# A change to a kernel

A Trainium2 kernel in Tile. Each change is traced through the code before it is run; then its result is given, and at the end why.

## The inputs

From the reference program:

~~~python
D_MODEL = 1024
BATCH = 1
SEQ = 2048
DEPTH = 1
DEC_BATCH = 8
DEC_SEQ = 16
PAST_LEN = 512
CHUNK = 64
M_HEADS = 4
M_HEAD_DIM = 128
M_WIDTH = M_HEADS * M_HEAD_DIM
A_Q_HEADS = 8
A_KV_HEADS = 2
A_HEAD_DIM = 64
A_GROUP = A_Q_HEADS // A_KV_HEADS
A_WIDTH = A_Q_HEADS * A_HEAD_DIM
KV_WIDTH = A_KV_HEADS * A_HEAD_DIM
MIX_WIDTH = M_WIDTH + A_WIDTH
IN_WIDTH = 4 * M_WIDTH + 2 * M_HEADS + A_WIDTH + 2 * KV_WIDTH
WINDOW = 128
WIN_CHUNKS = WINDOW // CHUNK
ROPE_THETA = 10000.0
D_FF = 2816
UP_WIDTH = 2 * D_FF
CONV_W = 3
LN_EPS = 1e-5
DEEPNORM_ALPHA = (2 * DEPTH) ** 0.25
DEEPNORM_BETA = (8 * DEPTH) ** -0.25
kernel_name = 'hybrid_mlstm_swa_convffn_stream_step'
_drawn_inputs = setup_inputs
def setup_inputs(seed: int = 0) -> dict:
    key = jax.random.key(seed)
    ks = jax.random.split(key, 24)
    def nrm(k, shape, scale):
        return jax.random.normal(k, shape, jnp.float32) * scale
    return {
        'x_prompt': nrm(ks[0], (BATCH, SEQ, D_MODEL), 1.0),
        'x_sample': nrm(ks[1], (DEC_BATCH, DEC_SEQ, D_MODEL), 1.0),
        'state_mlstm_C': nrm(ks[2], (DEPTH, DEC_BATCH, M_HEADS, M_HEAD_DIM, M_HEAD_DIM), 0.3),
        'state_mlstm_n': nrm(ks[3], (DEPTH, DEC_BATCH, M_HEADS, M_HEAD_DIM), 0.3),
        'state_mlstm_m': nrm(ks[4], (DEPTH, DEC_BATCH, M_HEADS), 1.0),
        'cache_swa_k': nrm(ks[5], (DEPTH, DEC_BATCH, WINDOW, A_KV_HEADS, A_HEAD_DIM), 1.0),
        'cache_swa_v': nrm(ks[6], (DEPTH, DEC_BATCH, WINDOW, A_KV_HEADS, A_HEAD_DIM), 1.0),
        'state_conv': nrm(ks[7], (DEPTH, DEC_BATCH, CONV_W - 1, UP_WIDTH), 1.0),
        'w_in': nrm(ks[8], (DEPTH, D_MODEL, IN_WIDTH), D_MODEL ** -0.5),
        'b_igate': nrm(ks[9], (DEPTH, M_HEADS), 0.1),
        'b_fgate': jnp.linspace(3.0, 6.0, M_HEADS, dtype=jnp.float32)[None, :] + nrm(ks[10], (DEPTH, M_HEADS), 0.1),
        'g_mlstm_norm': 1.0 + nrm(ks[11], (DEPTH, M_WIDTH), 0.02),
        'attn_sinks': nrm(ks[12], (DEPTH, A_Q_HEADS), 0.5),
        'w_out': nrm(ks[13], (DEPTH, MIX_WIDTH, D_MODEL), MIX_WIDTH ** -0.5 * DEEPNORM_BETA),
        'ln1_g': 1.0 + nrm(ks[14], (DEPTH, D_MODEL), 0.02),
        'ln1_b': nrm(ks[15], (DEPTH, D_MODEL), 0.02),
        'w_up': nrm(ks[16], (DEPTH, D_MODEL, UP_WIDTH), D_MODEL ** -0.5),
        'w_conv': nrm(ks[17], (DEPTH, CONV_W, UP_WIDTH), CONV_W ** -0.5),
        'b_conv': nrm(ks[18], (DEPTH, UP_WIDTH), 0.02),
        'w_down': nrm(ks[19], (DEPTH, D_FF, D_MODEL), D_FF ** -0.5 * DEEPNORM_BETA),
        'ln2_g': 1.0 + nrm(ks[20], (DEPTH, D_MODEL), 0.02),
        'ln2_b': nrm(ks[21], (DEPTH, D_MODEL), 0.02),
    }
def setup_inputs(seed=0):
    import zlib
    import numpy as np
    out = dict(_drawn_inputs(seed))
    spreads = {}
    factors = {'g_mlstm_norm': 21.665,
     'attn_sinks': 200.0,
     'ln1_g': 2.758,
     'ln1_b': 2.75,
     'b_conv': 6.948,
     'ln2_g': 25.864,
     'ln2_b': 24.016,
     'cache_swa_k': 6.852,
     'cache_swa_v': 5.457}
    for name, (base, spread) in spreads.items():
        noise = np.random.default_rng([zlib.crc32(name.encode()), seed]).standard_normal(out[name].shape)
        drawn = base * np.exp(spread * noise) if base else spread * noise
        out[name] = __import__('jax').numpy.asarray(drawn.astype(out[name].dtype))
    for name, factor in factors.items():
        out[name] = (out[name] * factor).astype(out[name].dtype)
    return out
~~~

## The kernel

This version passes the check below. Parts that the changes do not touch are left out, as marked.

~~~python
from contextlib import ExitStack
import numpy as np
import concourse.bass as bass
import concourse.tile as tile
from concourse import mybir
F32 = mybir.dt.float32
F32R = mybir.dt.float32r
AF = mybir.ActivationFunctionType
ALU = mybir.AluOpType
AX = mybir.AxisListType
P = 128
D = 1024
KD = D // P
SEQ = 2048
DB = 8
DS = 16
NPT = SEQ // P
NT = NPT + 1
TOK = NT * P
MH = 4
FF = 2816
NFF = FF // P
NUP = 2 * NFF
EPS = 1e-5
ALPHA = 2.0 ** 0.25
KSCALE = float(np.float32(128.0 ** -0.5))
NEG = -1e30
RING = 3
XBUFS = 10
BLOCKS = [[16, 0, 1], [2, 3, 4, 5], [6, 7, 8, 9], [10, 11, 12, 13], [14, 15]]
FBLOCKS = [[0, 1, 2, 3, 4, 5], [6, 7, 8, 9, 10, 11], [12, 13, 14, 15, 16]]
ORDER = ((0, 6), (0, 2), (0, 5), (1, 1), (0, 3), (1, 7), (0, 4))
SUMS = (6, 5, 7, 3)
AHEAD = 6
NK2 = NFF // 2
DORDER = (1, 2, 4, 6, 5, 3, 7)
DLAST = (1, 2, 4, 6, 5, 7, 3)
DUNITS = [range(k, min(k + 2, NK2)) for k in range(0, NK2, 2)]
def _consts():
# ... lines 40 to 42 left out
    c["mcau"] = np.where(l[:, None] <= l[None, :], 0.0, NEG).astype(np.float32)
    c["mblk"] = np.where((l[:, None] <= l[None, :]) & (l[:, None] // DS == l[None, :] // DS), 0.0, NEG).astype(np.float32)
    ch = l[:, None] // 64
    kc = l[None, :] // 64
    own = np.where(kc <= ch, 0.0, NEG)
    prev = np.where(kc >= ch, 0.0, NEG)
    c["mswa"] = np.stack([np.concatenate([prev, own], 1), np.concatenate([own, prev], 1)], 1).astype(np.float32)
    half = 32
    inv = (np.float32(10000.0) ** (-np.arange(half, dtype=np.float32) / np.float32(half))).astype(np.float32)
    pos = np.concatenate([np.arange(SEQ), 512 + np.tile(np.arange(DS), DB)]).astype(np.float32)
    ang = (pos[:, None] * inv[None, :]).astype(np.float32)
    rp = np.stack([np.cos(ang), np.sin(ang)], 1).astype(np.float32)
    c["rope"] = rp.reshape(NT, P, 2, half).transpose(1, 0, 2, 3)
    d4 = np.zeros((MH, MH, P), np.float32)
    for h in range(MH):
        d4[h, h] = 1.0
    c["delta"] = -d4
    oz = np.zeros((100, P), np.float32)
    oz[0:4] = 1.0
    oz[96:100] = 1.0
    c["onesz"] = oz
    dz = np.zeros((100, MH, P), np.float32)
    dz[32:36] = d4
    dz[64:68] = d4
    c["deltaz"] = dz
    segs = np.ones((MH, P), np.float32)
    segs[:, ::DS] = 0.0
    rst = np.zeros((MH, P), np.float32)
    rst[:, ::DS] = -3e38
    c["seg"] = np.stack([np.zeros((MH, P), np.float32), segs, rst], 1)
    return c
def _layout(i):
    f = lambda n: np.asarray(i[n], dtype=np.float32)
    a = dict(_consts())
    x = np.concatenate([f("x_prompt")[0], f("x_sample").reshape(P, D)], 0)
    a["x"] = x.reshape(NT, P, D)
    xo = np.concatenate([x[SEQ:], x[:SEQ]], 0)
    a["xT"] = xo.T.reshape(KD, P, TOK).transpose(1, 0, 2)
    w = f("w_in")[0]
    a["wqk"] = w[:, :1024].reshape(KD, P, 8, P).transpose(2, 1, 0, 3)
    qa = w[:, 2056:2568].reshape(D, 2, 4, 64).transpose(0, 2, 1, 3).reshape(D, 512)
    tm = np.stack([w[:, 1024:1536], w[:, 1536:2048], qa], 0)
    a["wtm"] = tm.reshape(3, 4, 2, P, 512).transpose(0, 1, 3, 2, 4)
    w4 = np.concatenate([w[:, 2052:2056], w[:, 2048:2052], w[:, 2568:2824]], 1)
    a["wg"] = w4.reshape(4, 2, P, 264).transpose(0, 2, 1, 3)
    wo = f("w_out")[0]
    wa = wo[512:].reshape(2, 4, 64, D).transpose(1, 0, 2, 3).reshape(512, D)
    wo = np.concatenate([wo[:512], wa], 0)
    a["wo"] = wo.reshape(4, 2, P, 2, 512).transpose(3, 0, 2, 1, 4)
    a["wup"] = f("w_up")[0].reshape(KD, P, NUP, P).transpose(2, 1, 0, 3)
    a["wdn"] = f("w_down")[0].reshape(NFF, P, D)
    a["cw"] = np.concatenate([f("w_conv")[0].reshape(3, NUP, P), f("b_conv")[0].reshape(1, NUP, P)], 0).transpose(2, 1, 0)
    a["sconv"] = f("state_conv")[0].reshape(DB, 2, NUP, P).transpose(3, 2, 0, 1)
    a["kcT"] = f("cache_swa_k")[0].reshape(DB, P, P).transpose(2, 0, 1)
    a["vc"] = f("cache_swa_v")[0].reshape(DB, P, P).transpose(1, 0, 2)
    c0 = f("state_mlstm_C")[0].transpose(2, 1, 0, 3)
    n0 = f("state_mlstm_n")[0].transpose(2, 1, 0)[..., None]
    a["cn0"] = np.concatenate([c0, n0], -1)
    a["m0"] = f("state_mlstm_m")[0].T
    gb = np.concatenate([f("b_fgate")[0], f("b_igate")[0]])
    a["gb"] = np.broadcast_to(gb, (P, 8))
    a["gm"] = f("g_mlstm_norm")
    sk = f("attn_sinks")[0].reshape(2, 4)
    a["sink"] = np.broadcast_to(sk.reshape(8), (P, 8))
    a["sinkx"] = np.repeat(sk.reshape(8), DS).reshape(P, 1)
    for n in ("ln1_g", "ln1_b", "ln2_g", "ln2_b"):
        a[n] = f(n)
    return {n: np.ascontiguousarray(v, dtype=np.float32) for n, v in a.items()}
OUTS = {
    "y": (NT, P, D),
    "cn_p": (P, MH, 129), "m_p": (MH, 1), "kv_p": (P, 256), "conv_p": (P, NUP, 2),
    "cn_s": (P, MH, DB, 129), "m_s": (MH, DB), "kv_s": (P, 256), "conv_s": (P, NUP, DB, 2),
}
def _results(r):
    C = np.ascontiguousarray
# ... lines 118 to 131 left out
    def __init__(self, p):
        self.t = 0.0
        self.done = {"m": -1, "a": -1, "s": False}
        self.p = p
        p.chains = self
        self.live = [[p.t_sample(), 0.0], [p.m_chain(), 0.0], [p.a_chain(), 0.0]]
    def step(self, c):
        r = next(c[0], None)
        if r is None:
            self.live.remove(c)
            return
        self.t += r[0]
        c[1] = self.t + r[1]
    def weave(self, dense):
        for cost in dense:
            self.t += cost
            for c in list(self.live):
                if c[1] <= self.t:
                    self.step(c)
    def ready(self, t):
        return self.done["s"] if t == NPT else min(self.done["m"], self.done["a"]) >= t
    def drain(self):
        while self.live:
            self.step(self.live[0])
    def until(self, t):
        while not self.ready(t):
            self.step(min(self.live, key=lambda c: c[1]))
class Prog:
    def __init__(self, tc, a):
        self.tc, self.nc, self.a = tc, tc.nc, a
    def pool(self, name, bufs=1, space=None, **kw):
        if space is not None:
            kw["space"] = space
        return self.tc.tile_pool(name=name, bufs=bufs, **kw)
    def split(self, hi, lo, src):
        nc = self.nc
        nc.scalar.copy(hi, src)
        nc.vector.tensor_sub(lo, src, hi.bitcast(F32))
    def mm3(self, out, ah, al, bh, bl, start, stop):
        mm = self.nc.tensor.matmul
        mm(out, ah, bh, start=start, stop=False)
        mm(out, ah, bl, start=False, stop=False)
        mm(out, al, bh, start=False, stop=stop)
    def run(self):
        PS = bass.MemoryType.PSUM
        nb = len(BLOCKS)
        with ExitStack() as es:
            def enter(*a, **k):
                cm = self.pool(*a, **k)
                return cm.__enter__(), cm
# ... lines 182 to 235 left out
    def setup(self):
        nc, a, cp, dp = self.nc, self.a, self.cp, self.dp
        self.ident = cp.tile([P, P], F32, name="ident")
        self.eps = cp.tile([P, 1], F32, name="eps")
        nc.vector.memset(self.eps, EPS)
        self.mhalf = cp.tile([P, 8], F32, name="mhalf")
        nc.vector.memset(self.mhalf, -0.5)
        self.zqk = [dp.tile([8, P, P * len(b)], F32, name=f"zqk{i}") for i, b in enumerate(BLOCKS)]
        self.zv = [dp.tile([P, 512], F32, name=f"zv{t}") for t in range(NT)]
        self.zog = [dp.tile([P, 512], F32, name=f"zog{t}") for t in range(NT)]
        self.zqa = [dp.tile([P, 512], F32, name=f"zqa{t}") for t in range(NT)]
        self.zkv = [dp.tile([P, 256], F32, name=f"zkv{t}") for t in range(NT)]
        self.zmix = [dp.tile([KD, P, P * len(b)], F32, name=f"zmix{i}") for i, b in enumerate(BLOCKS)]
        self.zh = [dp.tile([P, D], F32, name=f"zh{t}") for t in range(NT)]
        self.zw = [dp.tile([4, P, 1024], F32, name=f"zw{j}") for j in range(NFF)]
        self.zc = [dp.tile([P, 2, len(FBLOCKS[0]) * P], F32, name=f"zc{j}") for j in range(NFF)]
        self.zt = dp.tile([2, NK2, P, D], F32, name="zt")
        self.zf = [dp.tile([NFF, P, len(b) * P], F32, name=f"zf{i}") for i, b in enumerate(FBLOCKS)]
    def w_split(self, src, s0, s1, parts=1, pool=None):
        wp, n = self.wp, s0 * s1
        raw = wp.tile([P, 1024], F32, name="wraw", tag="wraw", bufs=4)
        if pool is None:
            hi = wp.tile([P, 1024], F32R, name="whi", tag="whi", bufs=5)
            lo = wp.tile([P, 1024], F32R, name="wlo", tag="wlo", bufs=5)
        else:
            hi = pool.tile([P, 1024], F32R, name="dhi", tag="dhi", bufs=3)
            lo = pool.tile([P, 1024], F32R, name="dlo", tag="dlo", bufs=3)
# ... lines 263 to 268 left out
    def w_specs(self):
        a = self.a
        specs = []
        for _ in BLOCKS:
            specs += [(a["wqk"][u], KD, P) for u in range(8)]
            specs += [(a["wg"][u], 2, 264) for u in range(4)]
            specs += [(a["wtm"][g, u], 2, 512) for g in range(3) for u in range(4)]
        for _ in BLOCKS:
            specs += [(a["wo"][h, u], 2, 512) for h in range(2) for u in range(4)]
        return specs
    def unit(self, i):
        while len(self.units) <= min(i, len(self.specs) - 1):
            self.units.append(self.w_split(*self.specs[len(self.units)], parts=1 if self.units else 4))
        return self.units[i] if i < len(self.units) else None
    def x_slice(self, b, k):
        nc, nb = self.nc, len(BLOCKS)
        W = len(BLOCKS[b % nb]) * P
        if b == 0 and k % 2:
            raw = self.wp.tile([P, 1024], F32, name="xraw", tag="wraw", bufs=4)
        else:
            raw = self.xp.tile([P, 512], F32, name="xraw", tag="xraw", bufs=3)
# ... lines 290 to 297 left out
        h = self.xp.tile([P, 512], F32R, name="xh", tag="xh", bufs=XBUFS)
        l = self.xp.tile([P, 512], F32R, name="xl", tag="xl", bufs=XBUFS)
# ... lines 300 to 302 left out
    def group(self, b, tiles, u0, N, last):
# ... lines 304 to 308 left out
        for r in rounds:
            ps = {i: self.dps.tile([P, 512], F32, name="dps", tag="dps") for i in r}
# ... lines 311 to 323 left out
    def i_block(self, b):
        nc = self.nc
        tiles = BLOCKS[b]
        n = len(tiles)
        W = n * P
# ... lines 329 to 334 left out
        for ft in range(8):
# ... lines 336 to 340 left out
            ps = self.dps.tile([P, 512], F32, name="dps", tag="dps")
# ... lines 342 to 350 left out
        self.gates[b] = ip_g = self.tp.tile([P, 4, 8], F32, name="gates", tag="gates", bufs=2)
# ... lines 352 to 374 left out
    def with_sums(self, b, dense):
        mine = range(max(4 * b - 4, 0), min(4 * b, NK2))
        for i, cost in enumerate(dense):
            yield cost
            if i % 16 == 8 and i // 48 < len(mine):
                self.d_sums(mine[i // 48], i // 16 % 3)
    def d_sums(self, k, step):
        nc, V = self.nc, self.nc.vector
        if step == 0:
            self.txy = x, y = [self.mp.tile([P, D], F32, name=n, tag=n, bufs=1) for n in ("tx", "ty")]
# ... lines 385 to 397 left out
    def rope(self, ps, nh, t, dst):
        nc, ip = self.nc, self.mp
        src = ps.rearrange("p (h s d) -> p h s d", h=nh, s=2)
        cos = self.ropet[:, t, 0:1, :].rearrange("p (a o) d -> p a o d", a=1).to_broadcast([P, nh, 2, 32])
        sin = self.ropet[:, t, 1:2, :].rearrange("p (a o) d -> p a o d", a=1).to_broadcast([P, nh, 2, 32])
        B = ip.tile([P, 512], F32, name="rb", tag="rb", bufs=1)
        A = self.zev()
# ... lines 405 to 410 left out
    def zev(self):
        return self.mp.tile([P, 512], F32, name="zev", tag="zev", bufs=3)
    def i_setup(self):
        nc, a, ip = self.nc, self.a, self.mp
        self.ropet = ip.tile([P, NT, 2, 32], F32, name="ropet", tag="ropet", bufs=1)
        nc.sync.dma_start(self.ropet, a["rope"])
        self.gm = ip.tile([P, 512], F32, name="gm", tag="gm", bufs=1)
        nc.sync.dma_start(self.gm, a["gm"].to_broadcast([P, 512]))
        nc.vector.tensor_scalar_mul(self.gm, self.gm, 0.5)
    def bank(self, shape, name):
        return self.tps.tile(shape, F32, name=name, tag="tb")
    def t_setup(self):
        nc, a, tp = self.nc, self.a, self.tp
        def ld(n):
            t = self.one("k_" + n, list(a[n].shape))
            nc.sync.dma_start(t, a[n])
            return t
        nc.sync.dma_start(self.ident, a["ident"])
        self.gb = ld("gb")
        self.mcau = ld("mcau")
        self.mblk = ld("mblk")
        self.mswa = ld("mswa")
        self.delta = ld("delta")
        self.seg = ld("seg")
        self.sink = ld("sink")
        self.sinkx = ld("sinkx")
        self.m0 = ld("m0")
        oz = self.work("hn", [100, P])
        nc.sync.dma_start(oz, a["onesz"])
        dz = self.work("kw", [100, MH, P])
        nc.sync.dma_start(dz, a["deltaz"])
        self.ae, self.me, self.re = [], [], []
        for i in range(2):
            for l, n, src, sh in ((self.ae, "ae", oz, [100, P]), (self.me, "me", oz, [100, P]), (self.re, "re", dz, [100, MH, P])):
                t = self.one(f"{n}{i}", sh, F32R)
                nc.vector.tensor_copy(t, src)
                l.append(t)
        self.kh, self.kl = [self.one(n, [P, RING, P], F32R) for n in ("kringh", "kringl")]
        self.vv = self.one("vring", [P, RING, 2, 2, 64], F32R)
        self.C = self.work("C", [P, MH, 129], bufs=2)
        nc.vector.memset(self.C, 0.0)
        self.mc = self.one("mc0", [MH, 1])
        nc.vector.memset(self.mc, 0.0)
    def one(self, n, sh, dt=F32):
        return self.tp.tile(sh, dt, name=n, tag=n, bufs=1)
    def work(self, tag, sh, dt=F32, bufs=1, name=None):
        return self.tp.tile(sh, dt, name=name or tag, tag=tag, bufs=bufs)
    def gate_logs(self, b):
        nc, tp = self.nc, self.tp
        n = len(BLOCKS[b])
        g = tp.tile([P, 4, 8], F32, name="g1", tag="g1", bufs=2)
        nc.vector.tensor_add(g[:, :n], self.gates[b][:, :n], self.gb.rearrange("p (o m) -> p o m", o=1).to_broadcast([P, n, 8]))
        x = g[:, :n, 0:4]
        w = [tp.tile([P, 4, 4], F32, name=f"gl{i}", tag=f"gl{i}", bufs=1)[:, :n] for i in range(5)]
        e, d, s, s2, p = w
        V = nc.vector
# ... lines 467 to 473 left out
        for c in (15.0, 13.0, 11.0, 9.0, 7.0, 5.0, 3.0):
            V.scalar_tensor_tensor(p, p, 1.0 / c, s2, op0=ALU.add, op1=ALU.mult)
        V.scalar_tensor_tensor(p, p, 1.0, s, op0=ALU.add, op1=ALU.mult)
        V.tensor_scalar_min(x, x, 0.0)
        V.scalar_tensor_tensor(x, p, -2.0, x, op0=ALU.mult, op1=ALU.add)
        return g
    def row(self, nm, dt=F32):
        return self.work("r_" + nm, [MH, P], dt, 1 if nm in ("b", "a", "x") else 2)
    def gate_rows(self, g, i):
        ps = self.bank([MH, 2, P], "pgr")
        self.nc.tensor.transpose(ps[:, 0], g[:, i, 0:4], self.ident)
        self.nc.tensor.transpose(ps[:, 1], g[:, i, 4:8], self.ident)
        return ps[:, 0], ps[:, 1]
    def hilo_rows(self, dst, src):
        nc = self.nc
        nc.vector.tensor_copy(dst[32:36], src)
        nc.vector.tensor_sub(dst[64:68], src, dst[32:36].bitcast(F32))
    def hilo_rhs(self, re, M):
        nc = self.nc
        h, l = self.row("Mh", F32R), self.row("Ml")
        nc.vector.tensor_copy(h, M)
        nc.vector.tensor_sub(l, M, h.bitcast(F32))
        bc = lambda r: r.rearrange("p (o m) -> p o m", o=1).to_broadcast([MH, MH, P])
        nc.gpsimd.tensor_tensor(re[0:4], bc(h.bitcast(F32)), self.delta, op=ALU.mult)
        nc.gpsimd.tensor_tensor(re[96:100], bc(l), self.delta, op=ALU.mult)
    def emt_row(self, b, M):
        y = self.row("y")
        self.nc.vector.scalar_tensor_tensor(y, b, -1.0, M, op0=ALU.mult, op1=ALU.subtract)
        return y
    def emt_cols(self, y):
        ps = self.bank([P, MH], "pemt")
        self.nc.tensor.transpose(ps, y, self.ident[:MH, :MH])
        emt = self.work("emt", [P, MH], bufs=2)
        self.nc.scalar.activation(emt, ps, AF.Exp)
        return emt
    def place(self, t):
        b = next(i for i, x in enumerate(BLOCKS) if t in x)
        return b, BLOCKS[b].index(t)
    def logs_of(self, b):
        if b not in self.glog:
            self.glog[b] = self.gate_logs(b)
        return self.glog[b]
    def m_chain(self):
        nc = self.nc
        while not self.chains.done["s"]:
            yield 0, 500
        pend = None
        for t in range(NPT):
            b, ti = self.place(t)
            while self.i_done <= b:
                yield 0, 500
            if pend is None:
                pend = self.m_rows(t, b, ti)
                yield 300, 7000
            else:
                yield 0, 1000
            hn = self.m_norm(*(yield from self.m_tile(t, b, ti, *pend)))
            pend = None
            if t + 1 < NPT and self.i_done > self.place(t + 1)[0]:
                pend = self.m_rows(t + 1, *self.place(t + 1))
            yield 300, 8000
            self.m_out(t, hn)
            self.chains.done["m"] = t
        nc.sync.dma_start(self.a["m_p"], self.mc)
        nc.sync.dma_start(self.a["cn_p"], self.C)
    def m_rows(self, t, b, ti):
        V = self.nc.vector
        lf, li = self.gate_rows(self.logs_of(b), ti)
        bc, a_, M = self.row("b"), self.row("a"), self.row("M")
        V.tensor_tensor_scan(bc, lf, self.seg[:, 0], 0.0, op0=ALU.add, op1=ALU.add)
        V.tensor_sub(a_, li, bc)
        V.tensor_tensor_scan(M, self.seg[:, 0], a_, self.mc, op0=ALU.add, op1=ALU.max)
        ae, me, re = self.ae[t % 2], self.me[t % 2], self.re[t % 2]
        self.hilo_rows(ae, a_)
        self.hilo_rows(me, self.mc.to_broadcast([MH, P]))
        self.hilo_rhs(re, M)
        y = self.emt_row(bc, M)
        self.mc = self.work("mc", [MH, 1], bufs=3)
        V.tensor_add(self.mc, bc[:, P - 1:P], M[:, P - 1:P])
        return ae, me, re, y
    def m_load(self, t, b, ti):
        nc = self.nc
        qk = self.work("qk", [P, 8, P], bufs=2)
        nc.sync.dma_start(qk, self.zqk[b][:, :, ti * P:(ti + 1) * P].rearrange("f p m -> p f m"))
        v1 = self.work("v1", [P, MH, 129], bufs=2)
        nc.sync.dma_start(v1[:, :, :P], self.zv[t].rearrange("p (h e) -> p h e", h=MH))
        nc.gpsimd.memset(v1[:, :, P:129], 1.0)
        og = self.work("og", [P, MH, P])
        nc.sync.dma_start(og, self.zog[t].rearrange("p (h e) -> p h e", h=MH))
        return qk, v1, og
    def m_weights(self, ae, re, mask):
        nc = self.nc
        pe = self.bank([P, MH, P], "pe")
        nc.tensor.matmul(pe.rearrange("p h l -> p (h l)"), ae, re.rearrange("p h l -> p (h l)"), start=True, stop=True)
        dt = self.work("dt", [P, MH, P])
        nc.vector.tensor_tensor(dt, pe, mask.rearrange("p (o m) -> p o m", o=1).to_broadcast([P, MH, P]), op=ALU.min)
        nc.scalar.activation(dt, dt, AF.Exp)
        return dt
    def m_inter(self, me, re):
        nc = self.nc
        pe = self.bank([P, MH, P], "pe2")
        nc.tensor.matmul(pe.rearrange("p h l -> p (h l)"), me, re.rearrange("p h l -> p (h l)"), start=True, stop=True)
        wi = self.work("wi", [P, MH, P])
        nc.scalar.activation(wi, pe, AF.Exp)
        return wi
    def m_scores(self, qk):
        ps = self.bank([P, MH, P], "pscore")
        for h in range(MH):
            self.nc.tensor.matmul(ps[:, h], qk[:, 4 + h], qk[:, h], start=True, stop=True)
        return ps
    def m_weighted(self, ps, dt):
        sd = self.work("sd", [P, MH, P])
        self.nc.vector.tensor_mul(sd, ps, dt)
        return sd
    def m_ktok(self, qk):
        ps = self.bank([P, MH, P], "pkt")
        for h in range(MH):
            self.nc.tensor.transpose(ps[:, h], qk[:, 4 + h], self.ident)
        return ps
    def m_norm(self, num, emt, og):
        nc = self.nc
        V = nc.vector
# ... lines 596 to 604 left out
        hn = self.work("hn", [P, MH, P])
# ... lines 606 to 614 left out
        for h in range(MH):
            nc.scalar.activation(hn[:, h], hn[:, h], AF.Copy, scale=s[:, h:h + 1])
        return hn
    def mix_out(self, t, k, mix):
        b, ti = self.place(t)
        self.nc.sync.dma_start(self.zmix[b][k:k + 4, :, ti * P:ti * P + P].rearrange("k p m -> p k m"), mix)
    def m_out(self, t, hn):
        nc = self.nc
        ps = self.bank([P, MH, P], "pht")
        for h in range(MH):
            nc.tensor.transpose(ps[:, h], hn[:, h], self.ident)
        mix = self.work("mixm", [P, 4, P])
        nc.scalar.copy(mix, ps)
        self.mix_out(t, 0, mix)
    def m_tile(self, t, b, ti, ae, me, re, y):
        nc = self.nc
        V = nc.vector
        qk, v1, og = self.m_load(t, b, ti)
        ps = self.m_scores(qk)
        kt = self.m_ktok(qk)
        wi = self.m_inter(me, re)
        dt = self.m_weights(ae, re, self.mcau)
        emt = self.emt_cols(y)
        sd = self.m_weighted(ps, dt)
        nc.gpsimd.tensor_mul(qk[:, 0:4], qk[:, 0:4], wi)
        kw = self.work("kw", [P, MH, P])
        V.tensor_mul(kw, kt, dt[:, :, P - 1:P].to_broadcast([P, MH, P]))
        yield 1900, 4500
        num = []
        for j in range(2):
            ps = self.bank([P, 2, 129], "pnum")
            for i in range(2):
                h = 2 * j + i
                nc.tensor.matmul(ps[:, i], sd[:, h], v1[:, h], start=True, stop=False)
                nc.tensor.matmul(ps[:, i], qk[:, h], self.C[:, h], start=False, stop=True)
            num.append(ps)
        Cn = self.work("C", [P, MH, 129], bufs=2)
        for j in range(2):
            ps = self.bank([P, 2, 129], "pcu")
            for i in range(2):
                h = 2 * j + i
                nc.tensor.matmul(ps[:, i], kw[:, h], v1[:, h], start=True, stop=True)
            for i in range(2):
                h = 2 * j + i
                V.scalar_tensor_tensor(Cn[:, h], self.C[:, h], wi[:, h, P - 1:P], ps[:, i], op0=ALU.mult, op1=ALU.add)
        self.C = Cn
        return num, emt, og
    def swa_load(self, t):
        nc = self.nc
        qa = self.work("qa", [P, 512])
        nc.sync.dma_start(qa, self.zqa[t])
        kv = self.work("kva", [P, 256])
        nc.sync.dma_start(kv, self.zkv[t])
        pq = self.bank([P, 4, P], "pq")
        for j in range(4):
            nc.tensor.transpose(pq[:, j], qa[:, j * P:(j + 1) * P], self.ident)
        pk = self.bank([P, P], "pk")
        nc.tensor.transpose(pk, kv[:, :P], self.ident)
        return kv, pq, pk
    def a_chain(self):
        while not self.chains.done["s"]:
            yield 0, 500
        for t in range(NPT):
            while self.i_done <= self.place(t)[0]:
                yield 0, 500
            yield from self.swa(t)
            self.chains.done["a"] = t
    def swa(self, t):
        nc = self.nc
        V = nc.vector
# ... lines 685 to 700 left out
        N = nk * P
# ... lines 702 to 747 left out
    def t_sample(self):
        nc, a = self.nc, self.a
        V = nc.vector
# ... lines 751 to 755 left out
        b, ti = self.place(t)
        lf, li = self.gate_rows(self.logs_of(b), ti)
        bc, a_, M, ar = [self.row(n) for n in ("b", "a", "M", "x")]
        V.tensor_tensor_scan(bc, self.seg[:, 1], lf, 0.0, op0=ALU.mult, op1=ALU.add)
        V.tensor_sub(a_, li, bc)
        V.tensor_copy(ar, a_)
        V.tensor_max(ar[:, ::DS], ar[:, ::DS], self.m0)
        V.tensor_tensor_scan(M, self.seg[:, 2], ar, 0.0, op0=ALU.add, op1=ALU.max)
        ms = self.one("r_ms", [MH, DB])
        V.tensor_add(ms, bc[:, DS - 1::DS], M[:, DS - 1::DS])
        nc.sync.dma_start(a["m_s"], ms)
        x = self.row("x")
        b3 = lambda r: r.rearrange("p (b l) -> p b l", b=DB)
        V.tensor_sub(b3(x), b3(M), self.m0.rearrange("p (b o) -> p b o", o=1).to_broadcast([MH, DB, DS]))
        self.hilo_rhs(self.re[0], x)
        self.hilo_rows(self.ae[1], a_)
        self.hilo_rhs(self.re[1], M)
        y = self.emt_row(bc, M)
        yield 300, 10000
        qk, v1, og = self.m_load(t, b, ti)
        wi = self.m_inter(self.me[1], self.re[0])
        dt = self.m_weights(self.ae[1], self.re[1], self.mblk)
        emt = self.emt_cols(y)
        sd = self.m_weighted(self.m_scores(qk), dt)
        qw = qk[:, 0:4]
        nc.gpsimd.tensor_mul(qw, qw, wi)
        kt = self.m_ktok(qk)
        ktok = self.work("kw", [P, MH, P])
        V.tensor_copy(ktok, kt)
        qm = [self.work("sc", [P, DB * P], bufs=2, name="qm") for i in range(2)]
        for q in qm:
            nc.gpsimd.memset(q, 0.0)
        yield 1900, 6000
        num = []
        last = lambda w, h, b0, n: w[:, h, DS - 1::DS].rearrange("p (b o) -> p b o", o=1)[:, b0:b0 + n].to_broadcast([P, n, 129])
        for j in range(2):
            ps = self.bank([P, 2, 129], "pnum")
# ... lines 793 to 813 left out
        hn = self.m_norm(num, emt, og)
# ... lines 815 to 818 left out
    def swa_sample(self):
        nc, a = self.nc, self.a
        V = nc.vector
# ... lines 822 to 830 left out
        NK = P + DS
        HB = DB // 2
# ... lines 833 to 881 left out
        self.mix_out(t, 4, mix)
    def norm_last(self, y, g, bb, dst, st):
        nc, V = self.nc, self.nc.vector
        mv, s = self.stats(y, st)
        for c in (slice(0, 512), slice(512, 1024)):
            V.scalar_tensor_tensor(y[:, c], y[:, c], mv[:, 0:1], g[:, c], op0=ALU.subtract, op1=ALU.mult)
        for c in (slice(0, 512), slice(512, 1024)):
            V.scalar_tensor_tensor(y[:, c], y[:, c], s[:, 0:1], bb[:, c], op0=ALU.mult, op1=ALU.add)
            nc.sync.dma_start(dst[:, c], y[:, c])
    def stats(self, y, st=None):
        nc = self.nc
        V = nc.vector
        half = st is not None
        if not half:
            st = self.wp.tile([P, 2, 6], F32, name="lst", tag="lst", bufs=2)
        mv = self.wp.tile([P, 2], F32, name="lmv", tag="lmv", bufs=2)
        s = self.wp.tile([P, 2], F32, name="lsc", tag="lsc", bufs=2)
# ... lines 899 to 904 left out
    def norm(self, y, g, bb):
        for _ in self.norm_steps(y, g, bb):
            pass
    def norm_steps(self, y, g, bb, adder=None):
        nc = self.nc
        V = nc.vector
        mv, s = self.stats(y)
        yield
        V.scalar_tensor_tensor(s[:, 1:2], mv[:, 0:1], -1.0, s[:, 0:1], op0=ALU.mult, op1=ALU.mult)
        nc.scalar.activation(y, y, AF.Identity, bias=s[:, 1:2], scale=s[:, 0:1])
        V.tensor_mul(y, y, g)
        (adder or nc.gpsimd).tensor_add(y, y, bb)
    def o_setup(self):
        self.ln1 = []
        for n in ("ln1_g", "ln1_b"):
            t = self.mp.tile([P, D], F32, name="o_" + n, tag="o_" + n)
            self.nc.sync.dma_start(t, self.a[n].to_broadcast([P, D]))
            self.ln1.append(t)
    def o_block(self, b):
        nc, nb = self.nc, len(BLOCKS)
        tiles = BLOCKS[b]
        ys = []
        for t in tiles:
            y = self.mp.tile([P, D], F32, name="ymix", tag="ymix", bufs=4)
# ... lines 929 to 941 left out
    def f_setup(self):
        nc, a, fp = self.nc, self.a, self.fp
        one = lambda n, sh, dt=F32: fp.tile(sh, dt, name=n, tag=n, bufs=1)
# ... lines 945 to 959 left out
    def f_hT(self, b):
        nc, fp = self.nc, self.fp
        self.hraw[b] = R = fp.tile([P, KD, 768], F32, name="hraw", tag="hraw", bufs=1)
        tiles = FBLOCKS[b]
        hs = {}
        tags = ["hst", "hst"] + (["hh7", "hl7", "hh6", "hl6"] if b == 0 else [])
        def load(ti):
            if ti < len(tiles):
                tag = tags[ti] if ti < len(tags) else "hst"
                hs[ti] = fp.tile([P, D], F32, name="hst", tag=tag, bufs=2 if tag == "hst" else 1)
                nc.sync.dma_start(hs[ti], self.zh[tiles[ti]])
        for ti in range(len(tags)):
            load(ti)
        yield
        for ti in range(len(tiles)):
            for i in range(2):
                ps = self.fup.tile([P, 4, P], F32, name="fht", tag="fht", bufs=2)
# ... lines 977 to 982 left out
    def f_tokens(self, b, *steps):
        V = self.nc.vector
        R, W = self.hraw[b], len(FBLOCKS[b]) * P
        h = W // 2
        r1, r2, r3, r4 = R[:, :4, :h], R[:, :4, h:W], R[:, 4:, :h], R[:, 4:, h:W]
        src = {1: r1, 7: r2, 6: r2, 2: r3, 5: r1, 3: r4, 4: r3}
        for s in steps:
# ... lines 990 to 997 left out
            else:
                pool = self.fp if s in (1, 7, 6) else self.f3 if s == 4 else self.f2
                hi = pool.tile([P, 4, 384], F32R, name=f"hh{s}", tag=f"hh{s}", bufs=1)
                lo = pool.tile([P, 4, 384], F32R, name=f"hl{s}", tag=f"hl{s}", bufs=1)
                self.split(hi[:, :, :h], lo[:, :, :h], src[s])
                self.hc[b, s] = hi[:, :, :h], lo[:, :, :h]
    def f_slot(self, dt=F32R):
        self.slot = (self.slot + 1) % 2
        return self.wp.tile([P, KD, P], dt, name="uw", tag=("whi", "wlo")[self.slot], bufs=5)
    def f_raw(self, b, j):
        nc = self.nc
        v, g = [self.wp.tile([P, KD, P], F32, name=n, tag="wraw", bufs=4) for n in ("wv", "wg")]
        nc.sync.dma_start(v, self.a["wup"][j])
        if b == 0:
            nc.sync.dma_start(g, self.a["wup"][NFF + j])
        else:
            nc.sync.dma_start(g[:, 4:], self.a["wup"][NFF + j][:, 4:])
        self.wr[b, j] = v, g
    def f_next(self):
        nc, V = self.nc, self.nc.vector
# ... lines 1018 to 1048 left out
    def f_ups(self, n):
# ... lines 1050 to 1052 left out
        self.banks = [[pool.tile([P, 512], F32, name=n, tag=n) for _ in range(3)] for pool, n in ((self.fup, "fup"), (self.dps, "dps"))]
# ... lines 1054 to 1082 left out
    def f_written(self, i):
        for c in range(4):
            self.nc.tensor.matmul(self.banks[i][1][:, c * P:(c + 1) * P], self.ident, self.ident, start=c == 0, stop=c == 3, skip_group_check=True)
    def f_product(self, b, j, s):
        h = len(FBLOCKS[b]) * P // 2
        ps = self.banks[j % 2][{1: 0, 2: 0, 6: 1, 5: 1, 3: 1, 7: 2, 4: 2}[s]][:, :h]
        wh, wl = self.wc.pop((b, j, s))
        hh, hl = self.hc[b, s]
        mm = self.nc.tensor.matmul
        for k in range(4):
            for i, (l, r) in enumerate(((wh, hh), (wh, hl), (wl, hh))):
                mm(ps, l[:, k], r[:, k], start=s in (1, 7) and k == 0 and i == 0, stop=k == 3 and i == 2, skip_group_check=True)
    def f_after(self, b, j, s):
        nc, f2 = self.nc, self.f2
        V, S = nc.vector, nc.scalar
        W = len(FBLOCKS[b]) * P
        h = W // 2
        has_s = NPT in FBLOCKS[b]
        WP = W - P if has_s else W
        n = WP + (DB * (DS + 2) if has_s else 0)
        A, B, C = [x[:, :h] for x in self.banks[j % 2]]
# ... lines 1104 to 1108 left out
        if s == 6:
            u = f2.tile([P, 2, 770], F32, name="u", tag="u", bufs=1)
            self.u = u, *[f2.tile([P, 384], F32, name=m, tag=m, bufs=1)[:, :h] for m in ("u2", "u4")]
# ... lines 1112 to 1134 left out
        c = self.f3.tile([P, 2, 768], F32, name="cc", tag="cc", bufs=2)[:, :, :n]
# ... lines 1136 to 1149 left out
        if b and i is not None:
            W0 = len(FBLOCKS[0]) * P
            c = self.f3.tile([P, 2, 768], F32, name="cc", tag="cc", bufs=2)[:, :, :W0]
            nc.sync.dma_start(c, self.zc[i])
            self.f_gate(c, 0, i, W0, W0)
    def f_gate(self, c, b, j, WP, n):
        nc, V = self.nc, self.nc.vector
        W = len(FBLOCKS[b]) * P
        th = self.f3.tile([P, 768], F32, name="th", tag="th", bufs=1)[:, :n]
        nc.scalar.activation(th, c[:, 1], AF.Tanh, scale=0.5)
        V.scalar_tensor_tensor(th, th, 1.0, c[:, 1], op0=ALU.add, op1=ALU.mult)
        V.tensor_mul(c[:, 0], th, c[:, 0])
        nc.sync.dma_start(self.zf[b][j, :, :WP], c[:, 0, :WP])
        if n > WP:
            nc.sync.dma_start(self.zf[b][j, :, WP:].rearrange("p (b l) -> p b l", b=DB),
                              c[:, 0, WP:].rearrange("p (b l) -> p b l", b=DB)[:, :, 2:])
# ... lines 1166 to 1179 left out
    def d_shape(self, b):
        n = len(FBLOCKS[b])
        return n // 2 * P, (n % 2) * P
    def d_load(self, b, q, u):
        h, one = self.d_shape(b)
        if u == 0:
            pool, tag = (self.fp, "hraw") if q == 1 else (self.f2, f"r{q}")
            self.dr[b, q] = pool.tile([P, NK2, 384], F32, name=f"r{q}", tag=tag, bufs=1)
        r = self.dr[b, q]
        k0 = 0 if q in (1, 3) else NK2
        c0 = 0 if q in (1, 2) else h
# ... lines 1191 to 1193 left out
        if one and q in (1, 2):
            self.nc.sync.dma_start(r[:, ks, h:h + one], z[:, :, 2 * h:])
    def d_weights(self):
        if self.nw >= len(self.dseq):
            return
        b, s, u = self.dseq[self.nw]
        self.nw += 1
        ks = DUNITS[u]
        m, k0, c0 = {1: (None, 0, 0), 2: (None, NK2, 0), 3: (None, NK2, 512), 5: (0, 0, 0), 7: (0, 0, 512), 4: (1, 0, 0), 6: (1, 0, 512)}[s]
        src = self.a["wdn"] if m is None else self.zt[m]
        src = src[k0 + ks[0]:k0 + ks[-1] + 1, :, c0:c0 + 512].rearrange("k p n -> p k n")
        self.dw[b, s, u] = self.w_split(src, len(ks), 512)
    def d_tokens(self):
        if self.nt >= len(self.dseq):
            return
        V = self.nc.vector
        b, s, u = self.dseq[self.nt]
        self.nt += 1
        h, one = self.d_shape(b)
# ... lines 1213 to 1215 left out
        w = self.fp.tile([P, 2, 2, 384], F32R, name="fu", tag=("hh1", "hl1", "hh7", "hl7", "hh6", "hl6")[self.ring % 6], bufs=1)
# ... lines 1217 to 1232 left out
    def f_downs(self):
        nc, a, f2 = self.nc, self.a, self.f2
        V, S = nc.vector, nc.scalar
        mm = nc.tensor.matmul
        ln2 = []
        for n in ("ln2_g", "ln2_b"):
            t = self.fp.tile([P, D], F32, name="f_" + n, tag="hst", bufs=2)
# ... lines 1240 to 1247 left out
        x = [self.fup.tile([P, 512], F32, name="fht", tag="fht", bufs=2) for _ in range(2)]
        banks = self.banks[0] + self.banks[1] + x
        for bank in x:
# ... lines 1251 to 1256 left out
        st = self.wp.tile([P, 2, 6], F32, name="st", tag="st", bufs=1)
        def product(s, p, units):
            ps = banks[role[s][2 if p == np_ else p]]
            c = slice(p * P, p * P + P)
            for u in units:
                wh, wl, fh, fl = ops[u]
                n = len(DUNITS[u])
                for k in range(n):
                    for i, (l, r) in enumerate(((fh, wh), (fh, wl), (fl, wh))):
                        mm(ps, l[:, k, c], r[:, k], start=s in (1, 4, 7) and u == 0 and k == 0 and i == 0,
                           stop=u == nu - 1 and k == n - 1 and i == 2, skip_group_check=True)
        def after(s, p):
# ... lines 1269 to 1284 left out
            elif s == 3:
                add(ta, 1, ps, True)
                pending.append(finish(ta, b, s))
        def add(t, half, ps, first):
            y = ys[t][:, half * 512:half * 512 + 512]
            if first:
                V.scalar_tensor_tensor(y, y, ALPHA, ps, op0=ALU.mult, op1=ALU.add)
            else:
                V.tensor_add(y, y, ps)
        def finish(t, b, step):
            if b == nb - 1 and step == 3:
                self.norm_last(ys[t], *ln2, a["y"][t], st if t == last_tile else None)
                return
            end = b == nb - 1
            yield from self.norm_steps(ys[t], *ln2, V if end else nc.gpsimd)
            (nc.sync if end else nc.gpsimd).dma_start(a["y"][t], ys[t])
        pending = []
        for g, (b, s, u) in enumerate(self.dseq):
# ... lines 1303 to 1306 left out
            if 0 <= u - 2 < len(ts):
                t = ts[u - 2]
                ys[t] = f2.tile([P, D], F32, name="yacc", tag="yacc", bufs=6)
# ... lines 1310 to 1337 left out
def kernel(**inputs):
    import concourse.bacc as bacc
    from concourse.bass_utils import run_bass_kernel_spmd
    arrays = _layout(inputs)
    nc = bacc.Bacc("TRN2", target_bir_lowering=False, num_devices=1)
    args = {n: nc.dram_tensor(n, v.shape, F32, kind="ExternalInput").ap() for n, v in arrays.items()}
    for n, s in OUTS.items():
        args[n] = nc.dram_tensor(n, s, F32, kind="ExternalOutput").ap()
    with tile.TileContext(nc) as tc:
        Prog(tc, args).run()
    r = run_bass_kernel_spmd(nc, [arrays], core_ids=[0])
    return _results(r.results[0])
~~~

## The check

Each version is built for the chip and then run in the instruction-level simulator with its race detector on. The run must end, and the outputs must be finite and agree with the reference within bounds. A version can fail by a data race, a semaphore race, a deadlock, NaN or inf, wrong values, a read of memory that it has not written, or a refusal by the build. The simulator fills memory that was never written with NaN and refuses most reads of bytes that still belong to an earlier tile. Tile gives a tile its slot at its first write; tiles of one tag take their slots in the order in which the code first writes them, while other ready work may be reordered; a deadlock over slots is found when the kernel is built.

## Change 1, to the kernel above

~~~diff
--- before.py
+++ after.py
@@ -53,18 +53,10 @@
     ang = (pos[:, None] * inv[None, :]).astype(np.float32)
     rp = np.stack([np.cos(ang), np.sin(ang)], 1).astype(np.float32)
     c["rope"] = rp.reshape(NT, P, 2, half).transpose(1, 0, 2, 3)
-    d4 = np.zeros((MH, MH, P), np.float32)
+    sel = np.zeros((36, MH, P), np.float32)
     for h in range(MH):
-        d4[h, h] = 1.0
-    c["delta"] = -d4
-    oz = np.zeros((100, P), np.float32)
-    oz[0:4] = 1.0
-    oz[96:100] = 1.0
-    c["onesz"] = oz
-    dz = np.zeros((100, MH, P), np.float32)
-    dz[32:36] = d4
-    dz[64:68] = d4
-    c["deltaz"] = dz
+        sel[h, h] = sel[32 + h, h] = -1.0
+    c["sel"] = sel
     segs = np.ones((MH, P), np.float32)
     segs[:, ::DS] = 0.0
     rst = np.zeros((MH, P), np.float32)
@@ -430,21 +422,19 @@
         self.mcau = ld("mcau")
         self.mblk = ld("mblk")
         self.mswa = ld("mswa")
-        self.delta = ld("delta")
         self.seg = ld("seg")
         self.sink = ld("sink")
         self.sinkx = ld("sinkx")
         self.m0 = ld("m0")
-        oz = self.work("hn", [100, P])
-        nc.sync.dma_start(oz, a["onesz"])
-        dz = self.work("kw", [100, MH, P])
-        nc.sync.dma_start(dz, a["deltaz"])
-        self.ae, self.me, self.re = [], [], []
+        raw = self.work("kw", [36, MH, P])
+        nc.sync.dma_start(raw, a["sel"])
+        self.sel = self.one("sel", [36, MH, P], F32R)
+        nc.vector.tensor_copy(self.sel, raw)
+        self.hl = [self.one(f"hl{i}", [36, P], F32R) for i in range(2)]
+        self.ay = [self.one(f"ay{i}", [36, P]) for i in range(2)]
         for i in range(2):
-            for l, n, src, sh in ((self.ae, "ae", oz, [100, P]), (self.me, "me", oz, [100, P]), (self.re, "re", dz, [100, MH, P])):
-                t = self.one(f"{n}{i}", sh, F32R)
-                nc.vector.tensor_copy(t, src)
-                l.append(t)
+            nc.vector.memset(self.ay[i], 0.0)
+            nc.vector.tensor_copy(self.hl[i], self.ay[i])
         self.kh, self.kl = [self.one(n, [P, RING, P], F32R) for n in ("kringh", "kringl")]
         self.vv = self.one("vring", [P, RING, 2, 2, 64], F32R)
         self.C = self.work("C", [P, MH, 129], bufs=2)
@@ -484,28 +474,24 @@
         self.nc.tensor.transpose(ps[:, 0], g[:, i, 0:4], self.ident)
         self.nc.tensor.transpose(ps[:, 1], g[:, i, 4:8], self.ident)
         return ps[:, 0], ps[:, 1]
-    def hilo_rows(self, dst, src):
-        nc = self.nc
-        nc.vector.tensor_copy(dst[32:36], src)
-        nc.vector.tensor_sub(dst[64:68], src, dst[32:36].bitcast(F32))
-    def hilo_rhs(self, re, M):
-        nc = self.nc
-        h, l = self.row("Mh", F32R), self.row("Ml")
-        nc.vector.tensor_copy(h, M)
-        nc.vector.tensor_sub(l, M, h.bitcast(F32))
-        bc = lambda r: r.rearrange("p (o m) -> p o m", o=1).to_broadcast([MH, MH, P])
-        nc.gpsimd.tensor_tensor(re[0:4], bc(h.bitcast(F32)), self.delta, op=ALU.mult)
-        nc.gpsimd.tensor_tensor(re[96:100], bc(l), self.delta, op=ALU.mult)
-    def emt_row(self, b, M):
-        y = self.row("y")
-        self.nc.vector.scalar_tensor_tensor(y, b, -1.0, M, op0=ALU.mult, op1=ALU.subtract)
-        return y
-    def emt_cols(self, y):
-        ps = self.bank([P, MH], "pemt")
-        self.nc.tensor.transpose(ps, y, self.ident[:MH, :MH])
+    def hilo(self, i, src):
+        nc, dst = self.nc, self.hl[i]
+        nc.vector.tensor_copy(dst[0:4], src)
+        nc.vector.tensor_sub(dst[32:36], src, dst[0:4].bitcast(F32))
+    def y_row(self, i, b, M):
+        self.nc.vector.scalar_tensor_tensor(self.ay[i][32:36], b, -1.0, M, op0=ALU.mult, op1=ALU.subtract)
+    def m_cols(self, i, mp=None):
+        nc = self.nc
+        ps = self.bank([P, 40], "pcol")
+        if mp is not None:
+            nc.tensor.matmul(ps[:, 0:4], mp.to_broadcast([MH, P]), self.ident[:MH, :MH], start=True, stop=True)
+        nc.tensor.transpose(ps[:, 4:40], self.ay[i], self.ident[:36, :36])
+        c0 = 4 if mp is None else 0
+        col = self.work("col", [P, 8], bufs=2)
+        nc.vector.tensor_copy(col[:, c0:8], ps[:, c0:8])
         emt = self.work("emt", [P, MH], bufs=2)
-        self.nc.scalar.activation(emt, ps, AF.Exp)
-        return emt
+        nc.scalar.activation(emt, ps[:, 36:40], AF.Exp)
+        return col, emt
     def place(self, t):
         b = next(i for i, x in enumerate(BLOCKS) if t in x)
         return b, BLOCKS[b].index(t)
@@ -539,18 +525,16 @@
     def m_rows(self, t, b, ti):
         V = self.nc.vector
         lf, li = self.gate_rows(self.logs_of(b), ti)
-        bc, a_, M = self.row("b"), self.row("a"), self.row("M")
+        i = t % 2
+        bc, a_, M = self.row("b"), self.ay[i][0:4], self.row("M")
         V.tensor_tensor_scan(bc, lf, self.seg[:, 0], 0.0, op0=ALU.add, op1=ALU.add)
         V.tensor_sub(a_, li, bc)
         V.tensor_tensor_scan(M, self.seg[:, 0], a_, self.mc, op0=ALU.add, op1=ALU.max)
-        ae, me, re = self.ae[t % 2], self.me[t % 2], self.re[t % 2]
-        self.hilo_rows(ae, a_)
-        self.hilo_rows(me, self.mc.to_broadcast([MH, P]))
-        self.hilo_rhs(re, M)
-        y = self.emt_row(bc, M)
-        self.mc = self.work("mc", [MH, 1], bufs=3)
+        self.hilo(i, M)
+        self.y_row(i, bc, M)
+        mp, self.mc = self.mc, self.work("mc", [MH, 1], bufs=3)
         V.tensor_add(self.mc, bc[:, P - 1:P], M[:, P - 1:P])
-        return ae, me, re, y
+        return i, mp
     def m_load(self, t, b, ti):
         nc = self.nc
         qk = self.work("qk", [P, 8, P], bufs=2)
@@ -561,20 +545,22 @@
         og = self.work("og", [P, MH, P])
         nc.sync.dma_start(og, self.zog[t].rearrange("p (h e) -> p h e", h=MH))
         return qk, v1, og
-    def m_weights(self, ae, re, mask):
-        nc = self.nc
-        pe = self.bank([P, MH, P], "pe")
-        nc.tensor.matmul(pe.rearrange("p h l -> p (h l)"), ae, re.rearrange("p h l -> p (h l)"), start=True, stop=True)
+    def m_rep(self, i):
+        pm = self.bank([P, MH, P], "pm")
+        for h in range(MH):
+            self.nc.tensor.matmul(pm[:, h], self.sel[:, h], self.hl[i], start=True, stop=True)
+        return pm
+    def m_weights(self, pm, col, mask):
+        nc = self.nc
         dt = self.work("dt", [P, MH, P])
-        nc.vector.tensor_tensor(dt, pe, mask.rearrange("p (o m) -> p o m", o=1).to_broadcast([P, MH, P]), op=ALU.min)
-        nc.scalar.activation(dt, dt, AF.Exp)
+        nc.vector.tensor_tensor(dt, pm, mask.rearrange("p (o m) -> p o m", o=1).to_broadcast([P, MH, P]), op=ALU.add)
+        for h in range(MH):
+            nc.scalar.activation(dt[:, h], dt[:, h], AF.Exp, bias=col[:, 4 + h:5 + h])
         return dt
-    def m_inter(self, me, re):
-        nc = self.nc
-        pe = self.bank([P, MH, P], "pe2")
-        nc.tensor.matmul(pe.rearrange("p h l -> p (h l)"), me, re.rearrange("p h l -> p (h l)"), start=True, stop=True)
+    def m_inter(self, pm, col):
         wi = self.work("wi", [P, MH, P])
-        nc.scalar.activation(wi, pe, AF.Exp)
+        for h in range(MH):
+            self.nc.scalar.activation(wi[:, h], pm[:, h], AF.Exp, bias=col[:, h:h + 1])
         return wi
     def m_scores(self, qk):
         ps = self.bank([P, MH, P], "pscore")
@@ -626,15 +612,16 @@
         mix = self.work("mixm", [P, 4, P])
         nc.scalar.copy(mix, ps)
         self.mix_out(t, 0, mix)
-    def m_tile(self, t, b, ti, ae, me, re, y):
+    def m_tile(self, t, b, ti, i, mp):
         nc = self.nc
         V = nc.vector
         qk, v1, og = self.m_load(t, b, ti)
         ps = self.m_scores(qk)
         kt = self.m_ktok(qk)
-        wi = self.m_inter(me, re)
-        dt = self.m_weights(ae, re, self.mcau)
-        emt = self.emt_cols(y)
+        pm = self.m_rep(i)
+        col, emt = self.m_cols(i, mp)
+        wi = self.m_inter(pm, col)
+        dt = self.m_weights(pm, col, self.mcau)
         sd = self.m_weighted(ps, dt)
         nc.gpsimd.tensor_mul(qk[:, 0:4], qk[:, 0:4], wi)
         kw = self.work("kw", [P, MH, P])
@@ -755,7 +742,8 @@
             yield 0, 500
         b, ti = self.place(t)
         lf, li = self.gate_rows(self.logs_of(b), ti)
-        bc, a_, M, ar = [self.row(n) for n in ("b", "a", "M", "x")]
+        bc, M, ar = [self.row(n) for n in ("b", "M", "x")]
+        a_ = self.ay[1][0:4]
         V.tensor_tensor_scan(bc, self.seg[:, 1], lf, 0.0, op0=ALU.mult, op1=ALU.add)
         V.tensor_sub(a_, li, bc)
         V.tensor_copy(ar, a_)
@@ -767,15 +755,16 @@
         x = self.row("x")
         b3 = lambda r: r.rearrange("p (b l) -> p b l", b=DB)
         V.tensor_sub(b3(x), b3(M), self.m0.rearrange("p (b o) -> p b o", o=1).to_broadcast([MH, DB, DS]))
-        self.hilo_rhs(self.re[0], x)
-        self.hilo_rows(self.ae[1], a_)
-        self.hilo_rhs(self.re[1], M)
-        y = self.emt_row(bc, M)
+        self.hilo(0, x)
+        self.hilo(1, M)
+        self.y_row(1, bc, M)
         yield 300, 10000
         qk, v1, og = self.m_load(t, b, ti)
-        wi = self.m_inter(self.me[1], self.re[0])
-        dt = self.m_weights(self.ae[1], self.re[1], self.mblk)
-        emt = self.emt_cols(y)
+        wi = self.work("wi", [P, MH, P])
+        nc.scalar.activation(wi, self.m_rep(0), AF.Exp)
+        pm = self.m_rep(1)
+        col, emt = self.m_cols(1)
+        dt = self.m_weights(pm, col, self.mblk)
         sd = self.m_weighted(self.m_scores(qk), dt)
         qw = qk[:, 0:4]
         nc.gpsimd.tensor_mul(qw, qw, wi)
~~~

### Trace

1. The hunks, in order.
- `_consts`: `delta`, `onesz`, `deltaz` go; `sel` [36,4,128] comes, −1 on partitions h and 32+h of slab h.
- `t_setup`: `ae`, `me`, `re` go; new are `raw` (tag `kw`), `sel` (F32R), `hl0/1` [36,128] F32R, `ay0/1` [36,128] F32.
- Helpers: `hilo`, `y_row`, `m_cols` (PSUM `pcol` [128,40], tag `tb`; SBUF `col`, bufs 2) replace the old four.
- `m_rows`: `a_` is `ay[i][0:4]`; returns `i, mp`.
- `m_rep` (PSUM `pm`, four matmuls); `m_weights` uses `ALU.add` in place of `ALU.min` and a per-head bias; `m_inter` reads `pm` with a bias.
- `m_tile` and `t_sample`: the new calls.

2. Who writes each new buffer first? `raw` by DMA, `sel` by `tensor_copy(self.sel, raw)`. `ay[i]` is cleared on all 36 partitions by `memset`, and `hl[i]` is copied from it. Partitions 4 to 31 therefore hold 0, both for the K=36 contraction and for the transpose. In `m_cols(1)` without `mp`, `c0 = 4`: only `ps[:, 4:8]` and `ps[:, 36:40]` are read, inside the transposed `ps[:, 4:40]`, and `m_weights` reads `col[:, 4:8]` only. In `m_tile`, `c0 = 0` and the matmul writes `ps[:, 0:4]`. No unwritten byte is read.

3. Values of `pm`. `pm[s,h,l] = Σ_k sel[k,h,s]·hl[k,l] = −(hi[h,l] + lo[h,l]) = −M[h,l]` on every partition s. The old product gave `a[h,s] − M[h,l]`. The new `dt` is `exp(−M[l] + mask[s,l] + a[s])`: column 4+h of `ps` is partition h of `ay`, which is `a_`, and `bias=col[:, 4 + h:5 + h]` picks it. Columns 36:40 are partitions 32:36, the `y_row` output `−b − M`, as in `emt_row`. `ps[s,h] = Σ_k mp[k]·ident[k,h] = mp[h]`, so `wi = exp(mp − M)`, the old quantity. In `t_sample` the old `me[1]` held only its ones rows, giving `exp(−x)`; `exp(m_rep(0))` with `hilo(0, x)` gives the same.

4. Does `add` match `min`? For s ≤ l the scan makes `M[l] ≥ a[s]`, the mask is 0, and the exponent is at most 0 up to rounding. For masked pairs `−M − 1e30 + a` rounds to −1e30, finite, the same argument the old `min` produced; the result is 0. The sum with the mask comes before the bias, so no large positive exponent forms. In the sample, `rst` restarts the scan every 16 columns and `mblk` masks across sequences. `M ≥ mp` and `x ≥ 0` keep `wi` at most 1. `a` and `mp` now stay fp32, and `lo` is rounded to F32R as in `hilo_rows`.

5. PSUM written-bits in `pcol`. The matmul has `start=True` on columns 0:4, partitions 0 to 127; the transpose then writes 4:40. The Trainium skill, "PSUM — Partial Sum Buffer", states that a first matmul clears the bits of the bank and leaves the data. Columns 4:40 are overwritten whether the transpose carries the flag or finds its bits clear, and columns 0:4 keep their data. In the sample the transpose stands alone in its bank, the form `gate_rows` has. The four `pm[:, h]` matmuls are single groups on disjoint 128-column ranges, 512 fp32 in all, one bank; nothing accumulates.

6. Two engines on one bank. `pm` is read by ScalarE in `m_inter` and VectorE in `m_weights`; `pcol` by VectorE (`tensor_copy`) and ScalarE (`emt`). The same skill page warns that two readers on one bank and quadrant collide. Each pair lies within one tile, and Tile serialises same-bank accesses of two engines within a tile. The TensorE writes use K=4, K=36 and K=128 operands, all starting at partition 0, so no second row tile enters a bank.

7. Slots of tag `tb`; the pool size is in `run`, left out. Old `m_tile` wrote pscore, pkt, pe2, pe, pemt; `pscore` is freed only after `dt`, which needs `pe`, and `pe2` was freed independently, so three banks were held at once. New order: pscore, pkt, pm, pcol. `sd` needs `dt`, `kw` needs `dt`, `dt` needs `pm` and `col`, `col` needs `pcol`: four banks are held at once. With a pool of three this would deadlock at build. Later in the unchanged `m_tile`, both `pnum` tiles stay until `m_norm`, written after the `pcu` tiles, which does not settle the pool size. The count is not printed, so this remains open, not a finding. `swa` tiles may interleave at the `yield`, but by then all four readers are already written in the code. In the sample: `m_rep(0)` is freed by one activation, then pm, pcol, pscore, pkt, each freed by work depending on earlier tiles only.

8. Buffer reuse over trips. Sample uses `hl[0]`, `hl[1]`, `ay[1]`; `m_chain` waits for `done["s"]`. t=0: i=0, `mp = mc0`, new `mc` slot 0. t=1: `m_rows(1)` follows `m_tile(0)`, i=1, `mp` slot 0, new slot 1. t=7: i=1, `mp` is the t=6 tile, slot 0, new slot 1. t=15: i=1, new slot 0, sent to `m_p`. Two `mc` tiles live against `bufs=3`. `mp` is captured before `self.mc` is rebound: `mp, self.mc = self.mc, self.work(...)`. `ay[i]` and `hl[i]` are rewritten two tiles later, after their readers in program order, which Tile tracks. `raw` on tag `kw` is released by its single copy. Tags `hl0`, `hl1` are in `tp`; `hl1` of `f_tokens` is in `fp`, another pool.

9. Operand legality. `tensor_sub(dst[32:36], src, dst[0:4])` has both SBUF inputs in quadrant 0, output at 32; the Trainium skill, "VectorE: DVE Perf Modes", restricts the start partitions of inputs, and these agree. `y_row` reads `b`, `M` at 0. The scan reads `seg`, `a_`, `mc` at 0. `tensor_tensor(dt, pm, mask)` has one PSUM input. `m_rep` pairs F32R with F32R, stationary [36,128], moving [36,128]. The bias pointers are SBUF fp32 [128,1]. The stationary operand `mp.to_broadcast([MH, P])` is fp32 with step 0 on the free dimension; the Trainium skill does not say whether that is accepted, so it stays a risk. The removed GpSimd products take only their own Tile waits with them. SBUF shrinks.

10. Weighing. No fault is certain from the printed lines. Possible, in order of meeting: a build refusal of the step-0 stationary operand, then a slot deadlock if `tb` has three banks. The riskiest new read, partitions 4 to 31 of `hl` and `ay`, is closed by `memset(self.ay[i], 0.0)` and the copy after it. The forecast is a pass.

Verdict before the run: it passes the check (chance of passing: 66 in 100).

### Result

The version passed the check. It also gave the right result on a Trainium2 chip.

## Why change 1 passed

A near version failed with a data race:

~~~text
PsumBankConflict: PSUM bank conflict (core 0): PE WRITE(pe_1267) and the earlier PE WRITE(pe_1267) both use PSUM bank 7, partitions 0-31, and nothing orders them: the earlier instruction is PE instruction #534 and engine PE is only synchronized with PE instructions through #485. PSUM collision: two Tensor Engine matmuls from different row tiles (stationary operands at SBUF partitions 0 and 32, tiling mode 32x128) write the same PSUM bank quadrant (partitions 0-127 and 0-127) without ordering. The PE array runs different row tiles of one tiling mode concurrently; on trn2 this is NRT error 1004 (PSUM_COLLISION) at 4 or more fp32 columns per matmul and silently wrong sums at 1-2 columns.
[cut]
~~~

From that version to this one (the hunks that bear on the fault; 8 others are left out):

~~~diff
--- before.py
+++ after.py
@@ -423,20 +423,22 @@
         self.mblk = ld("mblk")
         self.mswa = ld("mswa")
-        self.rowc = ld("rowc")
         self.seg = ld("seg")
         self.sink = ld("sink")
         self.sinkx = ld("sinkx")
         self.m0 = ld("m0")
-        self.ae, self.re = [[self.one(f"{n}{i}", [P, P], F32R) for i in range(2)] for n in ("ae", "re")]
-        self.me = [self.one(f"me{i}", [P, 1], F32R) for i in range(2)]
-        nc.vector.tensor_copy(self.me[1], self.rowc[:, 1, 1:2])
-        self.gx = [self.one(f"gx{i}", [P, 2 * MH, 32]) for i in range(2)]
-        for x in self.gx:
-            nc.gpsimd.memset(x, 0.0)
+        raw = self.work("kw", [36, MH, P])
+        nc.sync.dma_start(raw, a["sel"])
+        self.sel = self.one("sel", [36, MH, P], F32R)
+        nc.vector.tensor_copy(self.sel, raw)
+        self.hl = [self.one(f"hl{i}", [36, P], F32R) for i in range(2)]
+        self.ay = [self.one(f"ay{i}", [36, P]) for i in range(2)]
+        for i in range(2):
+            nc.vector.memset(self.ay[i], 0.0)
+            nc.vector.tensor_copy(self.hl[i], self.ay[i])
         self.kh, self.kl = [self.one(n, [P, RING, P], F32R) for n in ("kringh", "kringl")]
         self.vv = self.one("vring", [P, RING, 2, 2, 64], F32R)
         self.C = self.work("C", [P, MH, 129], bufs=2)
         nc.vector.memset(self.C, 0.0)
-        self.mc = self.one("mc0", [P, 1])
+        self.mc = self.one("mc0", [MH, 1])
         nc.vector.memset(self.mc, 0.0)
     def one(self, n, sh, dt=F32):
@@ -544,17 +546,21 @@
         nc.sync.dma_start(og, self.zog[t].rearrange("p (h e) -> p h e", h=MH))
         return qk, v1, og
-    def m_expo(self, ae, me, re, rm, mask):
-        nc = self.nc
-        pe, pe2 = [self.bank([P, MH, P], n) for n in ("pe", "pe2")]
+    def m_rep(self, i):
+        pm = self.bank([P, MH, P], "pm")
         for h in range(MH):
-            r = slice(32 * h, 32 * h + 4)
-            nc.tensor.matmul(pe[:, h], ae[r], re[r], start=True, stop=True)
-            nc.tensor.matmul(pe2[:, h], me[r].to_broadcast([4, P]), rm[r], start=True, stop=True)
+            self.nc.tensor.matmul(pm[:, h], self.sel[:, h], self.hl[i], start=True, stop=True)
+        return pm
+    def m_weights(self, pm, col, mask):
+        nc = self.nc
         dt = self.work("dt", [P, MH, P])
-        nc.vector.tensor_tensor(dt, pe, mask.rearrange("p (o m) -> p o m", o=1).to_broadcast([P, MH, P]), op=ALU.min)
-        nc.scalar.activation(dt, dt, AF.Exp)
+        nc.vector.tensor_tensor(dt, pm, mask.rearrange("p (o m) -> p o m", o=1).to_broadcast([P, MH, P]), op=ALU.add)
+        for h in range(MH):
+            nc.scalar.activation(dt[:, h], dt[:, h], AF.Exp, bias=col[:, 4 + h:5 + h])
+        return dt
+    def m_inter(self, pm, col):
         wi = self.work("wi", [P, MH, P])
-        nc.scalar.activation(wi, pe2, AF.Exp)
-        return wi, dt
+        for h in range(MH):
+            self.nc.scalar.activation(wi[:, h], pm[:, h], AF.Exp, bias=col[:, h:h + 1])
+        return wi
     def m_scores(self, qk):
         ps = self.bank([P, MH, P], "pscore")
~~~

The exposed place is the set of TensorE writes that share one PSUM bank. The deciding rule comes from the Trainium skill, "PSUM — Partial Sum Buffer": matmuls from different row tiles may not write one bank at the same time, and software must keep them apart. The message agrees with it.

The near version's `m_expo` sliced its operands with `r = slice(32 * h, 32 * h + 4)` and wrote all four heads into `pe[:, h]` and `pe2[:, h]`. Each tile is 4 × 128 = 512 fp32, one bank. Heads 0 and 1 start at partitions 0 and 32, which matches the message's "stationary operands at SBUF partitions 0 and 32, tiling mode 32x128". The message does not name the source lines, but it gives `pe_1267` for both writes, so they are the matmuls of heads 0 and 1 into `pe`.

The passing version also fills one bank with four matmuls: `matmul(pm[:, h], self.sel[:, h], self.hl[i], start=True, stop=True)`. The head is chosen on the free dimension of `sel`, so every stationary and moving operand covers partitions 0 to 35 and all share one row tile. The price is a contraction over partitions 4 to 31, which `memset(self.ay[i], 0.0)` and the copy into `self.hl[i]` make zero. Both writes into `pcol` also start at partition 0.

The trace in hindsight. Step 6 decided it: all TensorE operands start at partition 0, "so no second row tile enters a bank", the hazard that failed the near version. Step 10 did not rank it, naming the zeroed partitions instead. Step 5 has one slip without effect: `gate_rows` writes two transposes into its bank, so the transpose alone in its bank was the form of the removed `emt_cols`.

Step 7 rested on the size of the `tb` pool, in the left-out `run`; step 9 left the step-0 operand `mp.to_broadcast([MH, P])` open. The result settles both: the build found no slot deadlock with four banks held, it accepted the operand, and the chip run gave the right result.

To carry over. When a change puts several matmuls into one PSUM tile, list the start partition of each stationary operand: slices at 0, 32, 64, 96 are different row tiles and, in one tiling mode, may not write the same PSUM bank quadrant unordered, while slices along the free dimension from partition 0 stay in one row tile.
